# Decoder layer with pooled-gated mixer, top-4 expert feed-forward and gated projection

A Trainium2 kernel in raw Bass, and a series of changes to it. Each change is traced through the code, then its result is given.

The kernel runs one layer over 512 prompt tokens and 32 sample tokens, held as five row tiles: a window-pooling and spatial-gating mixer, a router that picks four experts per token, the expert feed-forward, and a gated tail with a final norm. Before the expert phase, tensor-engine results pass through a list of jobs that rotates over four pairs of PSUM banks, and `s_job` and `s_emptied` count filled and emptied jobs. In the expert phase the gpsimd engine gathers token rows by indirect DMA, the sync engine streams weight chunks through the six slots of `raw`, the scalar engine makes each chunk's high part, and the vector or gpsimd engine makes its low part. The tensor engine multiplies both parts, and the results are scattered back to DRAM. Each engine runs its own instruction stream, and counting semaphores order the accesses to shared buffers, some of them between instructions of one engine.

## The inputs

The reference program's inputs, by name, type and shape:

~~~text
x_prompt: float32 [1, 512, 1024]
x_sample: float32 [8, 4, 1024]
state_pool: float32 [1, 8, 15, 512]
p_prompt: float32 [1, 1, 512, 256]
p_sample: float32 [1, 8, 4, 256]
norm_mix: float32 [1, 1024]
w_in: float32 [1, 1024, 1536]
w_pool: float32 [1, 4, 128, 128]
pool_scale: float32 [1, 4, 128]
sgu_ln_g: float32 [1, 4, 128]
sgu_ln_b: float32 [1, 4, 128]
sgu_w: float32 [1, 4, 128, 128]
sgu_b: float32 [1, 4, 128]
w_out: float32 [1, 1024, 1024]
norm_ffn: float32 [1, 1024]
w_router: float32 [1, 1024, 32]
b_router: float32 [1, 32]
w_up: float32 [1, 32, 1024, 2048]
b_up: float32 [1, 32, 2048]
w_down: float32 [1, 32, 1024, 1024]
b_down: float32 [1, 32, 1024]
w_ple_gate: float32 [1, 1024, 1024]
w_ple_proj: float32 [1, 256, 1024]
norm_final: float32 [1024]
~~~

## The kernel

This version passes the check below. Parts that the changes do not touch are left out, as marked.

~~~python
from contextlib import ExitStack
import concourse.bass as bass
from concourse import mybir
F32 = mybir.dt.float32
F32R = mybir.dt.float32r
I32 = mybir.dt.int32
U32 = mybir.dt.uint32
ALU = mybir.AluOpType
ACT = mybir.ActivationFunctionType
AX = mybir.AxisListType
P = 128
RING = 6
SPLIT = 3
UP_CHUNKS = 8
DN_CHUNKS = 4
STEP_CHUNKS = UP_CHUNKS + DN_CHUNKS
POOL_LO = (4, 10)
NO_ROW = 4096
def build(nc, x_prompt, x_sample, state_pool, p_prompt, p_sample, norm_mix, w_in, w_pool, pool_scale,
          sgu_ln_g, sgu_ln_b, sgu_w, sgu_b, w_out, norm_ffn, w_router, b_router, w_up, b_up, w_down,
          b_down, w_ple_gate, w_ple_proj, norm_final,
          y_prompt, y_sample, new_pool_prompt, new_pool_sample, new_sgu_v):
    SEQ, D = x_prompt.shape[1:]
    DB, DS = x_sample.shape[:2]
    NS = DB * DS
    T = SEQ + NS
    TT = SEQ // P + 1
    LAST = TT - 1
    NT = [P] * LAST + [NS]
    PW = state_pool.shape[3]
    PB = state_pool.shape[2]
    G = PW // P
    WINDOWS = (2, 4, 8, 16)
    KD = D // P
    IN = w_in.shape[2]
    SG = (IN - PW) // 2
    E = w_router.shape[2]
    FF = w_down.shape[2]
    TOPK = 4
    PD = w_ple_proj.shape[1]
    KP = PD // P
    OVER = T * TOPK // P - 1
    NBLK = E + OVER + 2
    LEAD = 16
    SB = LEAD + DS
    EXT = LEAD + SEQ + DB * SB
    NORM_EPS, LN_EPS = 1e-6, 1e-5
    LIMIT, ALPHA = 7.0, 1.702
    xn_dram = nc.dram_tensor("xn_rows", [T, D], F32, kind="Internal").ap()
    y4_dram = nc.dram_tensor("expert_rows", [T * TOPK, D], F32, kind="Internal").ap()
# ... lines 51 to 53 left out
    with ctx:
        def sb(name, shape, dt=F32, scope=ctx):
            return scope.enter_context(nc.sbuf_tensor(name, shape, dt))
        def sem(name):
            return ctx.enter_context(nc.semaphore(name))
# ... lines 59 to 186 left out
        STORES = 3 + DB
        YB = 3
        ps = ctx.enter_context(nc.psum_tensor("ps", [P, 8, 512], F32))
        JOBS = [(("xT", t), "A") for t in range(TT)] + [(("misc", 0), "V"), (("blockw", 0), "V")]
# ... lines 191 to 202 left out
        JOB = {name: n for n, (name, _) in enumerate(JOBS)}
        EMPTIED = {}
        for n, (name, who) in enumerate(JOBS):
            EMPTIED[name] = sum(w == who for _, w in JOBS[:n + 1])
        TOTAL = {who: sum(w == who for _, w in JOBS) for who in "AV"}
        s_job = sem("job_filled")
        s_emptied = {"A": sem("job_emptied_act"), "V": sem("job_emptied_dve")}
        def bank(name, b=0):
            return ps[:, 2 * (JOB[name] % 4) + b, :]
        def banks(name):
            n = 2 * (JOB[name] % 4)
            return ps[:, n:n + 2, :]
        def job_free(pe, name):
            n = JOB[name]
            if n >= 4:
                old, who = JOBS[n - 4]
                pe.wait_ge(s_emptied[who], EMPTIED[old])
        def job_filled(eng, name):
            eng.wait_ge(s_job, JOB[name] + 1)
        ld = {n: sem("ld_" + n) for n in (
            "x gain w_in_v w_in_z small pool_w state sgu ln w_out gain2 router bias ple p gate gain_f".split())}
# ... lines 224 to 236 left out
        s_v = sem("v_normed")
        s_ext0 = sem("ext_zeroed")
        s_sum = sem("window_sums")
        s_diff = sem("diffs")
        s_mix = sem("mix_written")
        s_pad = sem("mix_padded")
        s_xrow = [sem(f"xn_rows_stored_{t}") for t in range(TT)]
        s_top = sem("tops")
        s_exp = sem("exps")
        s_mask = sem("masks")
        s_route = sem("routing_ready")
        s_bias = sem("bias_split")
        s_out = sem("outputs_stored")
# ... lines 250 to 278 left out
        s_gate = sem("gate_sigmoid")
        s_x3 = sem("x3_ready")
        s_sq3 = sem("squares3")
        s_var3 = sem("var3_ready")
        s_rstd3 = sem("rstd3_ready")
        s_orow = sem("out_rows_ready")
        s_ost = [sem("out_rows_stored_even"), sem("out_rows_stored_odd")]
        s_tchain = sem("tail_chain")
        gu = ps[:, 0:4, :].rearrange("p a b -> p (a b)")
        dn = ps[:, 4:6, :].rearrange("p a b -> p (a b)")
        tp = ps[:, 6:8, :].rearrange("p a b -> p (a b)")
        slot_sum = ps[:, 4, 0:1]
        LOS = {"V": [sum(c % STEP_CHUNKS not in POOL_LO for c in range(s)) for s in range(2 * STEP_CHUNKS + 1)],
               "P": [sum(c % STEP_CHUNKS in POOL_LO for c in range(s)) for s in range(2 * STEP_CHUNKS + 1)]}
        PER = {"V": STEP_CHUNKS - len(POOL_LO), "P": len(POOL_LO)}
        def lo_by(s):
            return "P" if s % STEP_CHUNKS in POOL_LO else "V"
        def wait_lo(eng, J, s):
            who = lo_by(s)
            eng.wait_ge(s_lo[who], PER[who] * J + LOS[who][s] + 1)
        def wait_hi(eng, J, s):
            eng.wait_ge(s_hi, STEP_CHUNKS * J + s + 1)
        def wait_landed(eng, J, s):
            eng.wait_ge(ring[s % RING], 32 * J + 16 * (s // RING) + 16)
        def tail_gate(act, t):
            act.wait_ge(s_gmm, t + 1)
            if t >= 2:
                act.wait_ge(s_x3, t - 1)
            act.activation(gate[:, t % 2, :], ps[:, 2 * (t % 2):2 * (t % 2) + 2, :].rearrange("p a n -> p (a n)"),
                           ACT.Sigmoid).then_inc(s_gate, 1)
            act.wait_ge(s_x3, t + 1)
            if t >= 1:
                act.wait_ge(s_sq3, t)
            act.activation(junk_t[:], resid[:, t, :], ACT.Square, accum_out=sq3[:, t:t + 1]).then_inc(s_sq3, 1)
        def gate_product(pe, t):
            pe.wait_ge(s_x2T, t + 1)
            pe.wait_ge(ld["gate"], 32)
            if t >= 2:
                pe.wait_ge(s_gate, t - 1)
            for k in range(KD):
                for b in range(2):
                    mm = pe.matmul(ps[:, 2 * (t % 2) + b, :], x2T[:, t % 2, k, :], gate_w[:, k, b * 512:(b + 1) * 512],
                                   start=(k == 0), stop=(k == KD - 1))
            mm.then_inc(s_gmm, 1)
        block = ctx.enter_context(nc.Block())
        @block.sync
        def _(sp):
            for t in range(LAST):
                sp.dma_start(resid[:, t, :], x_prompt[0, t * P:(t + 1) * P, :]).then_inc(ld["x"], 16)
            sp.wait_ge(s_resid0, 1)
            sp.dma_start(resid[0:NS, LAST, :], x_sample.rearrange("b s d -> (b s) d")).then_inc(ld["x"], 16)
            w_in_v = w_in.rearrange("a (k p) n -> p (a k) n", p=P)
            for k in range(0, KD, 2):
                sp.dma_start(w_in_sb[:, k:k + 2, PW + SG:], w_in_v[:, k:k + 2, PW + SG:]).then_inc(ld["w_in_v"], 16)
            for k in range(0, KD, 2):
                sp.dma_start(w_in_sb[:, k:k + 2, 0:PW + SG], w_in_v[:, k:k + 2, 0:PW + SG]).then_inc(ld["w_in_z"], 16)
            sp.wait_ge(s_job, JOB[("z", 2 * G - 1)] + 1)
            sp.dma_start(w_out_sb[:], w_out.rearrange("a (k p) n -> p (a k) n", p=P)).then_inc(ld["w_out"], 16)
            for t in range(TT):
                sp.wait_ge(s_xn, TT + t + 1)
                sp.dma_start(xn_dram[t * P:t * P + NT[t], :], xn[0:NT[t], t % 2, :]).then_inc(s_xrow[t], 16)
            sp.wait_ge(s_job, JOB[("out", LAST)] + 1)
            def raw_free(J, s):
                if isinstance(J, int):
                    if STEP_CHUNKS * J + s >= RING:
                        wait_hi(sp, J, s - RING)
                        wait_lo(sp, J, s - RING)
                    return
                who = lo_by(s - RING)
                hi = sp.to_reg(J * STEP_CHUNKS + (s - RING + 1))
                lo = sp.to_reg(J * PER[who] + (LOS[who][s - RING] + 1))
                sp.wait_ge(s_job, JOB[("out", LAST)] + 1)
                sp.wait_ge(s_hi, hi)
                sp.wait_ge(s_lo[who], lo)
            def load_up(J, s, e, c):
                raw_free(J, s)
                sp.dma_start(raw[:, s % RING, :], up_dram[bass.ds(e * UP_CHUNKS + c, 1), :, :].rearrange(
                    "a p n -> p (a n)")).then_inc(ring[s % RING], 16)
            def load_dn(J, s, e, c):
                raw_free(J, s)
                sp.dma_start(raw[:, s % RING, :].rearrange("p (j n) -> p j n", j=2),
                             dn_dram[bass.ds(e * DN_CHUNKS + c, 1), :, :, :].rearrange(
                                 "a p j n -> p (a j) n")).then_inc(ring[s % RING], 16)
            def step(J, e_up, e_dn):
                for c in range(UP_CHUNKS):
                    load_up(J, UP_CHUNKS + c, e_up, c)
                for c in range(DN_CHUNKS):
                    load_dn(J, 2 * UP_CHUNKS + c, e_dn, c)
            for c in range(UP_CHUNKS):
                load_up(0, c, 0, c)
            with sp.Fori(0, E - 1) as J:
                step(J, J + 1, J)
            sp.wait_ge(s_route, 1)
            n_over = sp.value_load(over_i[0:1, 0:1], min_val=0, max_val=OVER)
            with sp.Fori(0, OVER) as b:
# ... lines 374 to 378 left out
            for c in range(DN_CHUNKS):
                load_dn(n_over + (E - 1), UP_CHUNKS + c, e_dn, c)
            sp.wait_ge(s_y, n_over + E)
            sp.dma_start(gain_f[:], norm_final.partition_broadcast(P)).then_inc(ld["gain_f"], 16)
            gate_v = w_ple_gate.rearrange("a (k p) n -> p (a k) n", p=P)
# ... lines 384 to 387 left out
            for t in range(TT):
                if t >= YB:
                    sp.wait_ge(s_comb, t - YB + 1)
                sp.dma_start(raw[0:NT[t], 2 * (t % YB):2 * (t % YB) + 2, :].rearrange("p a n -> p (a n)"),
                             y4[t * P:t * P + NT[t], :]).then_inc(s_yk[t % YB], 16)
            for t in range(TT):
                sp.wait_ge(s_orow, t + 1)
                dst = y_prompt[0, t * P:(t + 1) * P, :] if t < LAST else y_sample.rearrange("b s d -> (b s) d")
                sp.dma_start(dst, out_rows[0:NT[t], t % 2, :]).then_inc(s_ost[t % 2], 16)
            sp.wait_ge(s_ost[0], 16 * ((TT + 1) // 2))
            sp.wait_ge(s_ost[1], 16 * (TT // 2))
            sp.wait_ge(s_out, 16 * STORES)
        @block.gpsimd
        def _(pool):
            chain = [0]
            def link(ins):
                chain[0] += 1
                ins.then_inc(s_pchain, 1)
                pool.wait_ge(s_pchain, chain[0])
            pool.memset(resid[:, LAST, :], 0.0).then_inc(s_resid0, 1)
            pool.memset(half_neg[:], -0.5).then_inc(s_const, 1)
            link(pool.memset(ident[:], 0.0))
# ... lines 410 to 469 left out
                                   ALU.pow).then_inc(s_lnr, 1)
            pool.wait_ge(s_lnr, TT)
            for t in range(TT):
                pool.wait_ge(s_var, TT + t + 1)
                pool.tensor_tensor(rstd2[:, t:t + 1], var2[:, t:t + 1], half_neg[:, 0:1], ALU.pow).then_inc(s_rstd, 1)
            pool.wait_ge(s_route, 1)
            for t in range(TT):
                pool.wait_ge(s_xrow[t], 16)
            pool.wait_ge(s_out, 16 * STORES)
            pool.wait_ge(s_emptied["A"], TOTAL["A"])
            pool.memset(x_rows[:], 0.0).then_inc(s_moe, 1)
            pool.wait_ge(s_moe, 1)
            last_token = pool.to_reg(T - 1)
            last_row = pool.to_reg(T * TOPK - 1)
            def gather(u):
                found, used = (u + 1, u) if isinstance(u, int) else (pool.to_reg(u + 1), pool.to_reg(u))
                pool.wait_ge(s_moe, 1)
                pool.wait_ge(s_rows, found)
                if not (isinstance(u, int) and u == 0):
                    pool.wait_ge(s_xtp, used)
                pool.indirect_dma_start(x_rows[:], None, xn_dram[:, :],
                                        bass.IndirectOffsetOnAxis(ap=token_of[:, 0:1], axis=0),
                                        bounds_check=last_token, oob_is_err=False).then_inc(s_gather, 16)
            def scatter(u, col):
                ready = u + 1 if isinstance(u, int) else pool.to_reg(u + 1)
                pool.wait_ge(s_moe, 1)
                pool.wait_ge(s_y, ready)
                pool.indirect_dma_start(y4_dram[:, :], bass.IndirectOffsetOnAxis(ap=rows[:, col:col + 1], axis=0),
                                        y_rows[:], None,
                                        bounds_check=last_row, oob_is_err=False).then_inc(s_scat, 16)
            def lo_part(J, s):
                wait_hi(pool, J, s)
                pool.tensor_tensor(w_lo[:, s % SPLIT, :], raw[:, s % RING, :], w_hi[:, s % SPLIT, :].bitcast(F32),
                                   ALU.subtract).then_inc(s_lo["P"], 1)
            def swish(u):
                pool.wait_ge(s_sig, u + 1)
                pool.tensor_tensor(sig[:], glu[:], sig[:], ALU.mult).then_inc(s_gs, 1)
            def step(J, scatters=True):
                for x in range(STEP_CHUNKS):
                    s = UP_CHUNKS + x
                    if x == 7:
                        gather(J + 2)
                        if scatters:
                            scatter(J - 1, 3)
                    if lo_by(s) == "P":
                        lo_part(J, s)
                swish(J + 1)
            gather(0)
            for s in range(UP_CHUNKS):
                if lo_by(s) == "P":
                    lo_part(0, s)
            gather(1)
            swish(0)
            step(0, scatters=False)
            with pool.Fori(1, E - 1) as J:
                step(J)
            n_over = pool.value_load(over_i[0:1, 0:1], min_val=0, max_val=OVER)
            with pool.Fori(0, OVER) as b:
                with pool.If(b < n_over):
                    step(b + (E - 1))
            for x in range(DN_CHUNKS):
                if lo_by(UP_CHUNKS + x) == "P":
# ... lines 532 to 538 left out
        def _(act):
# ... lines 540 to 587 left out
            act.wait_ge(s_v, TT)
            act.dma_start(new_sgu_v.rearrange("a b s c -> (a b s) c"), v_sb[0:NS, LAST, :]).then_inc(s_out, 16)
            act.wait_ge(s_mix, G + TT)
            act.wait_ge(s_out, 16 * STORES)
            for i in range(2):
                act.dma_start(bias_raw[i * E:(i + 1) * E, 0:2 * FF], b_up[0]).then_inc(ld["bias"], 16)
                act.dma_start(bias_raw[i * E:(i + 1) * E, 2 * FF:], b_down[0]).then_inc(ld["bias"], 16)
            act.dma_start(w_proj_sb[:], w_ple_proj.rearrange("a (k p) n -> p (a k) n", p=P)).then_inc(ld["ple"], 16)
            act.dma_start(p_sb[:, 0:LAST, :], p_prompt[0, 0].rearrange("(t p) n -> p t n", p=P)).then_inc(ld["p"], 16)
            act.wait_ge(s_p0, 1)
            act.dma_start(p_sb[0:NS, LAST, :], p_sample.rearrange("a b s n -> (a b s) n")).then_inc(ld["p"], 16)
            def square2(t):
                act.wait_ge(s_emptied["V"], EMPTIED[("out", t)])
                act.wait_ge(s_sq, TT + t)
                act.activation(junk[:], resid[:, t, :], ACT.Square, accum_out=sq2[:, t:t + 1]).then_inc(s_sq, 1)
            square2(0)
            for t in range(TT):
                if t + 1 < TT:
                    square2(t + 1)
                if t >= 2:
                    act.wait_ge(s_job, JOB[("logits", t - 2)] + 1)
                job_filled(act, ("h2T", t))
                act.activation(h2T[:, t % 2, :, :], banks(("h2T", t)).rearrange("p a (b n) -> p (a b) n", n=P),
# ... lines 611 to 621 left out
            for t in range(TT):
                job_filled(act, ("ple", t))
                act.activation(ple[:, t, :], banks(("ple", t)).rearrange("p a n -> p (a n)"),
                               ACT.Copy).then_inc(s_emptied["A"], 1)
            act.wait_ge(s_route, 1)
            def hi_part(J, s):
                wait_landed(act, J, s)
                if not (isinstance(J, int) and STEP_CHUNKS * J + s < SPLIT):
                    act.wait_ge(s_chunk, STEP_CHUNKS * J + s - SPLIT + 1)
                act.activation(w_hi[:, s % SPLIT, :], raw[:, s % RING, :], ACT.Copy).then_inc(s_hi, 1)
            def xT_high(u):
                act.wait_ge(s_xtp, u + 1)
                act.activation(xT_hi[:].rearrange("p k n -> p (k n)"), tp, ACT.Copy).then_inc(s_xhi, 1)
            def aT_high(u):
                act.wait_ge(s_atp, u + 1)
                act.activation(aT_hi[:].rearrange("p k n -> p (k n)"), tp, ACT.Copy).then_inc(s_ahi, 1)
            def sigmoid(u):
                act.wait_ge(s_glu, u + 1)
                act.activation(sig[:], glu[:], ACT.Sigmoid, scale=ALPHA).then_inc(s_sig, 1)
            def y_out(u, chunks):
                act.wait_ge(s_chunk, chunks)
                if not (isinstance(u, int) and u == 0):
                    act.wait_ge(s_scat, 16 * u)
                act.activation(y_rows[:], dn, ACT.Copy).then_inc(s_y, 1)
            def step(J, has_y=True):
                for x in range(STEP_CHUNKS):
                    hi_part(J, UP_CHUNKS + x)
                    if x == 2 and has_y:
                        y_out(J - 1, STEP_CHUNKS * J + UP_CHUNKS)
                    if x == 4:
                        aT_high(J)
                    if x == 10:
                        sigmoid(J + 1)
                xT_high(J + 2)
            act.wait_ge(s_moe, 1)
            for s in range(2):
                hi_part(0, s)
            xT_high(0)
            for s in range(2, UP_CHUNKS):
                hi_part(0, s)
            sigmoid(0)
            xT_high(1)
            step(0, has_y=False)
            with act.Fori(1, E - 1) as J:
                step(J)
            n_over = act.value_load(over_i[0:1, 0:1], min_val=0, max_val=OVER)
            with act.Fori(0, OVER) as b:
                with act.If(b < n_over):
                    step(b + (E - 1))
            hi_part(n_over + (E - 1), UP_CHUNKS)
# ... lines 672 to 687 left out
        def _(pe):
            pe.wait_ge(s_ident, 1)
            def transposes(name, src):
                job_free(pe, name)
                for k in range(KD):
                    mm = pe.transpose(bank(name, k // 4)[:, (k % 4) * P:(k % 4 + 1) * P], src[:, k * P:(k + 1) * P], ident[:])
                mm.then_inc(s_job, 1)
            for t in range(TT):
                pe.wait_ge(s_xn, t + 1)
# ... lines 697 to 704 left out
            for g in range(G):
                pe.transpose(bank(name, 1)[:, g * n:(g + 1) * n], state_sb[0:n, g * P:(g + 1) * P], ident[0:n, 0:n])
            pe.transpose(bank(name, 1)[:, G * n:G * n + G], scale4[:], ident[0:G, 0:G]).then_inc(s_job, 1)
            name = ("blockw", 0)
            job_free(pe, name)
            pe.wait_ge(s_chain, 1)
            pe.wait_ge(s_emptied["V"], EMPTIED[("misc", 0)])
            for h in range(G):
                mm = pe.matmul(bank(name)[0:NS, h * DS:(h + 1) * DS], rep[0:DS, :], wsT[0:DS, h, 0:DS], start=True, stop=True)
            mm.then_inc(s_job, 1)
            pe.wait_ge(ld["w_in_v"], 16 * (KD // 2))
            pe.wait_ge(s_emptied["A"], EMPTIED[("xT", LAST)])
            for t in range(TT):
                name = ("v", t)
                job_free(pe, name)
                for k in range(KD):
                    mm = pe.matmul(bank(name), actsT[:, k, t * P:(t + 1) * P], w_in_sb[:, k, PW + SG:],
                                   start=(k == 0), stop=(k == KD - 1))
                mm.then_inc(s_job, 1)
            pe.wait_ge(ld["w_in_z"], 16 * (KD // 2))
            for m in range(2 * G):
                name = ("z", m)
                job_free(pe, name)
                for k in range(KD):
                    w = w_in_sb[:, k, m * P:(m + 1) * P]
                    pe.matmul(bank(name), w, actsT[:, k, 0:SEQ], start=(k == 0), stop=(k == KD - 1))
                    mm = pe.matmul(bank(name, 1)[:, 0:NS], w, actsT[:, k, SEQ:T], start=(k == 0), stop=(k == KD - 1))
                mm.then_inc(s_job, 1)
            name = ("newpool", 0)
            job_free(pe, name)
# ... lines 735 to 737 left out
            for g in range(G):
                mm = pe.transpose(bank(name, 1)[0:NS, g * P:(g + 1) * P], new_cols[:, g, :], ident[:])
            mm.then_inc(s_job, 1)
            pe.wait_ge(ld["pool_w"], 16)
            for g in range(G):
# ... lines 743 to 745 left out
                pe.matmul(bank(name), w_pool_sb[:, g, :], diff[:, 0:SEQ], start=True, stop=True)
                pe.matmul(bank(name, 1)[:, 0:NS], w_pool_sb[:, g, :], diff[:, SEQ:T], start=True, stop=True).then_inc(s_job, 1)
            pe.wait_ge(s_emptied["V"], EMPTIED[("blockw", 0)])
            for t in range(TT):
# ... lines 750 to 752 left out
                for h in range(G):
                    v = v_sb[0:NT[t], t, h * P:(h + 1) * P]
                    w = wsT[:, h, :] if t < LAST else block_w[0:NS, h, :]
                    mm = pe.matmul(bank(name)[:, h * NT[t]:(h + 1) * NT[t]], v, w, start=True, stop=True)
                mm.then_inc(s_job, 1)
            pe.wait_ge(ld["w_out"], 16)
            pe.wait_ge(s_mix, G + TT)
            pe.wait_ge(s_pad, 1)
            pe.wait_ge(ld["router"], 32)
            pe.wait_ge(s_const, 14)
            for i in range(TT + 2):
                if i < TT:
                    name = ("out", i)
                    job_free(pe, name)
                    for b in range(2):
                        for k in range(KD):
                            mm = pe.matmul(bank(name, b), actsT[:, k, i * P:(i + 1) * P], w_out_sb[:, k, b * 512:(b + 1) * 512],
                                           start=(k == 0), stop=(k == KD - 1))
                    mm.then_inc(s_job, 1)
                if 0 <= i - 1 < TT:
                    pe.wait_ge(s_xn, TT + i)
                    transposes(("h2T", i - 1), xn[:, (i - 1) % 2, :])
                if 0 <= i - 2 < TT:
# ... lines 776 to 780 left out
                    for k in range(KD):
                        mm = pe.matmul(bank(name)[:, 0:E], h2T[:, t % 2, k, :], w_router_sb[:, k, :], start=False, stop=(k == KD - 1))
                    mm.then_inc(s_job, 1)
            name = ("rank", 0)
            job_free(pe, name)
# ... lines 786 to 792 left out
            for t in range(TT):
                mm = pe.matmul(bank(name, 1)[:, 0:E], ones[:], mask[:, t, :], start=(t == 0), stop=(t == LAST))
            mm.then_inc(s_job, 1)
            pe.wait_ge(ld["ple"], 16)
            pe.wait_ge(ld["p"], 32)
            for t in range(TT):
                name = ("pT", t)
                job_free(pe, name)
                for k in range(KP):
                    mm = pe.transpose(bank(name)[:, k * P:(k + 1) * P], p_sb[:, t, k * P:(k + 1) * P], ident[:])
                mm.then_inc(s_job, 1)
            for t in range(TT):
                name = ("ple", t)
                job_free(pe, name)
                pe.wait_ge(s_emptied["A"], EMPTIED[("pT", t)])
                for b in range(2):
                    for k in range(KP):
                        mm = pe.matmul(bank(name, b), pT[:, k, t * P:(t + 1) * P], w_proj_sb[:, k, b * 512:(b + 1) * 512],
                                       start=(k == 0), stop=(k == KP - 1))
                mm.then_inc(s_job, 1)
            pe.wait_ge(s_emptied["A"], TOTAL["A"])
            pe.wait_ge(s_emptied["V"], TOTAL["V"])
            def slots(u):
                pe.wait_ge(s_picks, u + 1)
                if not (isinstance(u, int) and u == 0):
                    pe.wait_ge(s_rows, u)
                if not (isinstance(u, int) and u <= 2):
                    pe.wait_ge(s_y, u - 2)
                for t in range(TT):
                    mm = pe.matmul(slot_sum, picks[:, t, :], tok_slot[:, 1, t:t + 1], start=(t == 0), stop=(t == LAST))
                mm.then_inc(s_rowps, 1)
            def x_transposes(u):
                pe.wait_ge(s_gather, 16 * u + 16)
                if not (isinstance(u, int) and u <= 1):
                    pe.wait_ge(s_alo, u - 1)
                elif u == 1:
                    pe.wait_ge(s_xlo, 1)
                for k in range(KD):
                    mm = pe.transpose(tp[:, k * P:(k + 1) * P], x_rows[:, k * P:(k + 1) * P], ident[:])
                mm.then_inc(s_xtp, 1)
            def a_transposes(u):
                pe.wait_ge(s_act, u + 1)
                pe.wait_ge(s_xlo, u + 2)
                for k in range(KD):
                    mm = pe.transpose(tp[:, k * P:(k + 1) * P], lin[:, k * P:(k + 1) * P], ident[:])
                mm.then_inc(s_atp, 1)
            def bias(out, oh, lo, hi):
                for c in range(lo, hi, 512):
                    pe.matmul(out[:, c - lo:c - lo + 512], oh[:], bias_hl[:, c:c + 512], start=True, stop=False,
                              skip_group_check=True)
# ... lines 843 to 855 left out
            def up_start(u):
                pe.wait_ge(s_xhi, u + 1)
                pe.wait_ge(s_xlo, u + 1)
                pe.wait_ge(s_oh, u + 1)
                if not (isinstance(u, int) and u == 0):
                    pe.wait_ge(s_lin, u)
                    pe.wait_ge(s_glu, u)
                bias(gu, oh_up, 0, 2 * FF)
            def up_chunk(J, s, c):
                products(J, s, gu, [(xT_hi[:, c, :], xT_lo[:, c, :], 0, 2 * FF)], c == UP_CHUNKS - 1)
            def dn_start(u, found):
                pe.wait_ge(s_ahi, u + 1)
                pe.wait_ge(s_alo, u + 1)
                pe.wait_ge(s_oh, u + 2)
                pe.wait_ge(s_rows, found)
                if not (isinstance(u, int) and u == 0):
                    pe.wait_ge(s_y, u)
                bias(dn, oh_dn, 2 * FF, 2 * FF + D)
            def dn_chunk(J, s, c):
                products(J, s, dn, [(aT_hi[:, 2 * c + j, :], aT_lo[:, 2 * c + j, :], j * D, D) for j in range(2)],
                         c == DN_CHUNKS - 1)
            def step(J):
                up_start(J + 1)
                for c in range(UP_CHUNKS):
                    up_chunk(J, UP_CHUNKS + c, c)
                    if c == 1:
                        a_transposes(J)
                    if c == 3:
                        slots(J + 2)
                for c in range(DN_CHUNKS):
                    if c == 0:
                        dn_start(J, J + 3)
                    dn_chunk(J, 2 * UP_CHUNKS + c, c)
                    if c == 0:
                        x_transposes(J + 2)
# ... lines 891 to 894 left out
            for c in range(UP_CHUNKS):
                up_chunk(0, c, c)
                if c == 3:
                    slots(1)
            x_transposes(1)
            step(0)
            with pe.Fori(1, E - 1) as J:
                step(J)
            n_over = pe.value_load(over_i[0:1, 0:1], min_val=0, max_val=OVER)
            with pe.Fori(0, OVER) as b:
                with pe.If(b < n_over):
                    step(b + (E - 1))
            J = n_over + (E - 1)
            a_transposes(J)
            dn_start(J, J + 2)
            for c in range(DN_CHUNKS):
                dn_chunk(J, UP_CHUNKS + c, c)
            pe.wait_ge(s_y, n_over + E)
            for t in range(TT):
                pe.wait_ge(s_comb, t + 1)
# ... lines 915 to 924 left out
        def _(dve):
            chain = [0]
            def link(ins):
                chain[0] += 1
                ins.then_inc(s_chain, 1)
                dve.wait_ge(s_chain, chain[0])
# ... lines 931 to 964 left out
            def layernorm_stats(t):
                n = NT[t]
                dve.wait_ge(s_emptied["A"], EMPTIED[("v", t)])
                for h in range(G):
                    ins = dve.bn_stats(stats[0:n, h, :], v_sb[0:n, t, h * P:(h + 1) * P])
                link(ins)
                for h in range(G):
                    ins = dve.bn_aggr(mean_var[0:n, t, h, :], stats[0:n, h, :])
                link(ins)
                dve.tensor_scalar(ln_var[0:n, t, :], mean_var[0:n, t, :, 1], LN_EPS, None, ALU.add).then_inc(s_lnv, 1)
# ... lines 975 to 982 left out
                def new(a):
                    return a.rearrange("p (b s) -> p b s", b=DB)[:, :, LEAD:]
# ... lines 985 to 987 left out
            def pool_out(g):
                name = ("pool", g)
                job_filled(dve, name)
                dve.tensor_scalar(actsT[:, g, 0:SEQ], bank(name), scaleT[:, g:g + 1], None, ALU.mult).then_inc(s_mix, 1)
                dve.tensor_scalar(actsT[:, g, SEQ:T], bank(name, 1)[:, 0:NS], scaleT[:, g:g + 1], None,
                                  ALU.mult).then_inc(s_emptied["V"], 1)
# ... lines 994 to 1009 left out
                link(dve.tensor_tensor(v, v, ln_g[0:n, :], ALU.mult))
                dve.tensor_tensor(v, v, ln_b[0:n, :], ALU.add).then_inc(s_v, 1)
            for t in range(TT):
                name = ("gating", t)
                n = NT[t]
                job_filled(dve, name)
                dve.wait_ge(s_mix, G + t)
                got = gated[:, 0:G * n].rearrange("p (h n) -> p h n", h=G)
                src = bank(name)[:, 0:G * n]
                if t < LAST:
                    add = dve.tensor_tensor(got, src.rearrange("p (h n) -> p h n", h=G), sgu_bias[:], ALU.add)
                    add.then_inc(s_emptied["V"], 1)
                else:
# ... lines 1023 to 1025 left out
                            src[:, h * n:(h + 1) * n].rearrange("p (b s) -> p b s", b=DB),
                            sgu_bias[:, h:h + 1, 0:DS].to_broadcast([P, DB, DS]), ALU.add)
                    add.then_inc(s_emptied["V"], 1)
                dve.wait_ge(s_emptied["V"], EMPTIED[name])
                dve.tensor_tensor(actsT[:, G:2 * G, t * P:t * P + n], got, uT[:, :, t * P:t * P + n],
                                  ALU.mult).then_inc(s_mix, 1)
            dve.wait_ge(s_mix, G + TT)
            dve.memset(p_sb[:, LAST, :], 0.0).then_inc(s_p0, 1)
            def logits_top(t):
                name = ("logits", t)
                job_filled(dve, name)
                dve.tensor_copy(logits[:, t, :], bank(name)[:, 0:E]).then_inc(s_emptied["V"], 1)
                dve.wait_ge(s_emptied["V"], EMPTIED[name])
                link(dve.max(top8[:, t, :], logits[:, t, :]))
                link(dve.max_index(top_i[:, t, :], top8[:, t, :], logits[:, t, :]))
                dve.tensor_scalar(neg_max[:, t:t + 1], top8[:, t, 0:1], -1.0, None, ALU.mult).then_inc(s_top, 1)
                link(dve.tensor_copy(top_f[:, t, :], top_i[:, t, 0:TOPK]))
                link(dve.tensor_tensor(chosen[:, t, :, :],
                                       expert_iota[:].rearrange("p (o e) -> p o e", o=1).to_broadcast([P, TOPK, E]),
                                       top_f[:, t, :].rearrange("p (k o) -> p k o", o=1).to_broadcast([P, TOPK, E]),
                                       ALU.is_equal))
                dve.tensor_reduce(mask[0:NT[t], t, :], chosen[0:NT[t], t, :, :].rearrange("p k e -> p e k"), AX.X,
                                  ALU.add).then_inc(s_mask, 1)
            dve.wait_ge(ld["gain2"], 16)
            dve.wait_ge(s_const, 14)
            for i in range(TT + 2):
# ... lines 1052 to 1060 left out
                if i < TT:
                    dve.wait_ge(s_sq, TT + i + 1)
                    dve.tensor_scalar(var2[:, i:i + 1], sq2[:, i:i + 1], 1.0 / D, NORM_EPS, ALU.mult, ALU.add).then_inc(s_var, 1)
                    dve.wait_ge(s_rstd, TT + i + 1)
                    if i >= 2:
                        job_filled(dve, ("h2T", i - 2))
                        dve.wait_ge(s_xrow[i - 2], 16)
                    dve.scalar_tensor_tensor(out=xn[:, i % 2, :], in0=resid[:, i, :], scalar=rstd2[:, i:i + 1], in1=gain2[:],
                                             op0=ALU.mult, op1=ALU.mult).then_inc(s_xn, 1)
            name = ("rank", 0)
            job_filled(dve, name)
            dve.tensor_copy(count[:], bank(name, 1)[:, 0:E])
            dve.tensor_copy(rank[:].rearrange("p t e -> p (t e)"), bank(name)[:, 0:TT * E]).then_inc(s_emptied["V"], 1)
# ... lines 1074 to 1087 left out
            def by_tile(a):
                return a.rearrange("p (o e) -> p o e", o=1).to_broadcast([P, TT, E])
# ... lines 1090 to 1109 left out
            dve.memset(bias_hl[2 * E:P, :].bitcast(F32), 0.0).then_inc(s_bias, 1)
            dve.wait_ge(s_exp, TT)
            link(dve.reciprocal(exp_rcp[:], exp_sum[:]))
            dve.tensor_tensor(topw[:], exps[:], exp_rcp[:].rearrange("p (t o) -> p t o", o=1).to_broadcast([P, TT, TOPK]), ALU.mult).then_inc(s_route, 1)
            dve.wait_ge(s_emptied["A"], TOTAL["A"])
            dve.wait_ge(s_moe, 1)
            LINKS = 5 + 2 + 1
            moe = {"base": 0, "n": 0}
            def mlink(ins):
                moe["n"] += 1
                ins.then_inc(s_chain, 1)
                dve.wait_ge(s_chain, moe["base"] + moe["n"])
            def find(u):
                mlink(dve.tensor_scalar(same_block[:], block_of[:], cur_block[:, 0:1], None, ALU.is_equal))
                mlink(dve.tensor_tensor(in_block[:], pos_row[:],
                                        same_block[:].rearrange("p (o t) e -> p o t e", o=1).to_broadcast([P, 2, TT, E]), ALU.mult))
                mlink(dve.tensor_reduce(tok_slot[:], in_block[:], AX.X, ALU.add))
                for t in range(TT):
                    ins = dve.tensor_scalar(picks[:, t, :], slot1[:], tok_slot[:, 0, t:t + 1], None, ALU.is_equal)
                ins.then_inc(s_picks, 1)
                mlink(dve.scalar_tensor_tensor(out=junk_b[:], in0=block_iota[:], scalar=cur_block[:, 0:1], in1=block_expert[:],
                                               op0=ALU.is_equal, op1=ALU.mult, accum_out=cur_expert[:]))
                mlink(dve.tensor_scalar(cur_block[:], cur_block[:], 1.0, None, ALU.add))
            def row_numbers(u):
                dve.wait_ge(s_rowps, u + 1)
                if not (isinstance(u, int) and u == 0):
                    dve.wait_ge(s_gather, 16 * u)
                mlink(dve.tensor_copy(rows_tmp[:], rows[:, 0:3]))
                dve.tensor_copy(rows[:, 1:4], rows_tmp[:])
                mlink(dve.tensor_scalar(rows[:, 0:1], slot_sum, float(NO_ROW), None, ALU.add))
                dve.tensor_scalar(token_of[:], rows[:, 0:1], 2, None, ALU.logical_shift_right).then_inc(s_rows, 1)
            def bias_picks(u):
                mlink(dve.tensor_copy(oh_dn[:], oh_up[:].bitcast(F32)))
                dve.tensor_scalar(oh_up[:], bias_row[:, 0:1].to_broadcast([P, P]), cur_expert[:, 0:1], None,
                                  ALU.is_equal).then_inc(s_oh, 1)
            def lo_part(J, s):
                wait_hi(dve, J, s)
                dve.tensor_tensor(w_lo[:, s % SPLIT, :], raw[:, s % RING, :], w_hi[:, s % SPLIT, :].bitcast(F32),
                                  ALU.subtract).then_inc(s_lo["V"], 1)
            def xT_low(u):
                dve.wait_ge(s_xhi, u + 1)
                dve.tensor_tensor(xT_lo[:].rearrange("p k n -> p (k n)"), tp, xT_hi[:].rearrange("p k n -> p (k n)").bitcast(F32),
                                  ALU.subtract).then_inc(s_xlo, 1)
            def aT_low(u):
                dve.wait_ge(s_ahi, u + 1)
                dve.tensor_tensor(aT_lo[:].rearrange("p k n -> p (k n)"), tp, aT_hi[:].rearrange("p k n -> p (k n)").bitcast(F32),
                                  ALU.subtract).then_inc(s_alo, 1)
            def clamps(u, chunks):
                dve.wait_ge(s_chunk, chunks)
                dve.tensor_scalar(glu[:], gu[:, 0:FF], LIMIT, None, ALU.min).then_inc(s_glu, 1)
                dve.tensor_scalar(lin[:], gu[:, FF:], LIMIT, -LIMIT, ALU.min, ALU.max).then_inc(s_lin, 1)
            def activation(u):
                dve.wait_ge(s_gs, u + 1)
                dve.wait_ge(s_lin, u + 1)
                dve.scalar_tensor_tensor(out=lin[:], in0=lin[:], scalar=1.0, in1=sig[:], op0=ALU.add,
                                         op1=ALU.mult).then_inc(s_act, 1)
            def step(J):
                moe["n"] = 0
                for x in range(STEP_CHUNKS):
                    s = UP_CHUNKS + x
                    if x == 1:
                        find(J + 2)
                    if lo_by(s) == "V":
                        lo_part(J, s)
                    if x == 4:
                        aT_low(J)
                    if x == 6:
                        row_numbers(J + 2)
                    if x == 10:
                        clamps(J + 1, STEP_CHUNKS * J + 2 * UP_CHUNKS)
                activation(J + 1)
                bias_picks(J + 2)
                xT_low(J + 2)
                assert moe["n"] == LINKS
# ... lines 1184 to 1202 left out
            activation(0)
            bias_picks(1)
            xT_low(1)
            before_steps = moe["base"] + moe["n"]
            moe["base"] = before_steps
            step(0)
            with dve.Fori(1, E - 1) as J:
                moe["base"] = J * LINKS + before_steps
                step(J)
            n_over = dve.value_load(over_i[0:1, 0:1], min_val=0, max_val=OVER)
            with dve.Fori(0, OVER) as b:
                with dve.If(b < n_over):
                    moe["base"] = (b + (E - 1)) * LINKS + before_steps
                    step(b + (E - 1))
            J = n_over + (E - 1)
# ... lines 1218 to 1225 left out
            def tlink(ins):
                tail[0] += 1
                ins.then_inc(s_tchain, 1)
                dve.wait_ge(s_tchain, tail[0])
            def combine(t):
                n = NT[t]
                dve.wait_ge(s_yk[t % YB], 16 * (t // YB + 1))
                x = resid[0:n, t, :]
                yk = raw[0:n, 2 * (t % YB):2 * (t % YB) + 2, :].rearrange("p a (b d) -> p (a b) d", d=D)
                for k in range(TOPK):
                    ins = dve.scalar_tensor_tensor(out=x, in0=yk[:, k, :], scalar=topw[0:n, t, k:k + 1], in1=x,
                                                   op0=ALU.mult, op1=ALU.add)
                    if k < TOPK - 1:
                        tlink(ins)
                ins.then_inc(s_comb, 1)
            def finish(t):
# ... lines 1242 to 1244 left out
                tlink(dve.tensor_tensor(g, g, ple[:, t, :], ALU.mult))
                dve.tensor_tensor(resid[:, t, :], resid[:, t, :], g, ALU.add).then_inc(s_x3, 1)
                dve.wait_ge(s_sq3, t + 1)
                dve.tensor_scalar(var3[:, t:t + 1], sq3[:, t:t + 1], 1.0 / D, NORM_EPS, ALU.mult, ALU.add).then_inc(s_var3, 1)
                dve.wait_ge(s_rstd3, t + 1)
                if t >= 2:
                    dve.wait_ge(s_ost[t % 2], 16 * (t // 2))
                dve.scalar_tensor_tensor(out=out_rows[:, t % 2, :], in0=resid[:, t, :], scalar=rstd3[:, t:t + 1], in1=gain_f[:],
                                         op0=ALU.mult, op1=ALU.mult).then_inc(s_orow, 1)
            for t in range(TT):
                combine(t)
                if t >= 2:
                    finish(t - 2)
            finish(LAST - 1)
            finish(LAST)
_INS = ["x_prompt", "x_sample", "state_pool", "p_prompt", "p_sample", "norm_mix", "w_in", "w_pool", "pool_scale",
        "sgu_ln_g", "sgu_ln_b", "sgu_w", "sgu_b", "w_out", "norm_ffn", "w_router", "b_router", "w_up", "b_up",
        "w_down", "b_down", "w_ple_gate", "w_ple_proj", "norm_final"]
_OUTS = [(1, 512, 1024), (8, 4, 1024), (1, 1, 15, 512), (1, 8, 15, 512), (1, 8, 4, 512)]
def kernel(**inputs):
# ... lines 1265 to 1270 left out
    for name in _INS:
        a = _np.ascontiguousarray(inputs[name])
        arrays[f"in_{name}_dram"] = a
        args.append(nc.dram_tensor(f"in_{name}_dram", a.shape, _mybir.dt.from_np(a.dtype), kind="ExternalInput").ap())
    for i, shape in enumerate(_OUTS):
        args.append(nc.dram_tensor(f"out_{i}_dram", shape, _mybir.dt.from_np(_np.dtype("float32")), kind="ExternalOutput").ap())
# ... lines 1277 to 1280 left out
~~~

## The check

Each version is built for the chip and then run in the instruction-level simulator with its race detector on. The run must end, and the outputs must be finite and agree with the reference within bounds. A version can fail by a data race (a PSUM bank conflict among them), a semaphore race, a deadlock, NaN or inf, wrong values, a read of memory that it has not written, or a refusal by the build. The simulator fills memory that was never written with NaN and refuses most reads of bytes that still belong to an earlier tile.

## Change 1, to the kernel above

~~~diff
--- before.py
+++ after.py
@@ -240,7 +240,7 @@
         s_diff = sem("diffs")
         s_mix = sem("mix_written")
         s_pad = sem("mix_padded")
-        s_xrow = [sem(f"xn_rows_stored_{t}") for t in range(TT)]
+        s_xrow = sem("xn_rows_stored")
         s_top = sem("tops")
         s_exp = sem("exps")
         s_mask = sem("masks")
@@ -282,7 +282,7 @@
         s_var3 = sem("var3_ready")
         s_rstd3 = sem("rstd3_ready")
         s_orow = sem("out_rows_ready")
-        s_ost = [sem("out_rows_stored_even"), sem("out_rows_stored_odd")]
+        s_ost = sem("out_rows_stored")
         s_tchain = sem("tail_chain")
         gu = ps[:, 0:4, :].rearrange("p a b -> p (a b)")
         dn = ps[:, 4:6, :].rearrange("p a b -> p (a b)")
@@ -336,7 +336,7 @@
             sp.dma_start(w_out_sb[:], w_out.rearrange("a (k p) n -> p (a k) n", p=P)).then_inc(ld["w_out"], 16)
             for t in range(TT):
                 sp.wait_ge(s_xn, TT + t + 1)
-                sp.dma_start(xn_dram[t * P:t * P + NT[t], :], xn[0:NT[t], t % 2, :]).then_inc(s_xrow[t], 16)
+                sp.dma_start(xn_dram[t * P:t * P + NT[t], :], xn[0:NT[t], t % 2, :]).then_inc(s_xrow, 16)
             sp.wait_ge(s_job, JOB[("out", LAST)] + 1)
             def raw_free(J, s):
                 if isinstance(J, int):
@@ -345,11 +345,11 @@
                         wait_lo(sp, J, s - RING)
                     return
                 who = lo_by(s - RING)
-                hi = sp.to_reg(J * STEP_CHUNKS + (s - RING + 1))
-                lo = sp.to_reg(J * PER[who] + (LOS[who][s - RING] + 1))
-                sp.wait_ge(s_job, JOB[("out", LAST)] + 1)
+                hi = sp.snap(J * STEP_CHUNKS + (s - RING + 1))
+                lo = sp.snap(J * PER[who] + (LOS[who][s - RING] + 1))
                 sp.wait_ge(s_hi, hi)
                 sp.wait_ge(s_lo[who], lo)
+                sp.wait_ge(s_job, JOB[("out", LAST)] + 1)
             def load_up(J, s, e, c):
                 raw_free(J, s)
                 sp.dma_start(raw[:, s % RING, :], up_dram[bass.ds(e * UP_CHUNKS + c, 1), :, :].rearrange(
@@ -393,9 +393,8 @@
             for t in range(TT):
                 sp.wait_ge(s_orow, t + 1)
                 dst = y_prompt[0, t * P:(t + 1) * P, :] if t < LAST else y_sample.rearrange("b s d -> (b s) d")
-                sp.dma_start(dst, out_rows[0:NT[t], t % 2, :]).then_inc(s_ost[t % 2], 16)
-            sp.wait_ge(s_ost[0], 16 * ((TT + 1) // 2))
-            sp.wait_ge(s_ost[1], 16 * (TT // 2))
+                sp.dma_start(dst, out_rows[0:NT[t], t % 2, :]).then_inc(s_ost, 16)
+            sp.wait_ge(s_ost, 16 * TT)
             sp.wait_ge(s_out, 16 * STORES)
         @block.gpsimd
         def _(pool):
@@ -473,8 +472,7 @@
                 pool.wait_ge(s_var, TT + t + 1)
                 pool.tensor_tensor(rstd2[:, t:t + 1], var2[:, t:t + 1], half_neg[:, 0:1], ALU.pow).then_inc(s_rstd, 1)
             pool.wait_ge(s_route, 1)
-            for t in range(TT):
-                pool.wait_ge(s_xrow[t], 16)
+            pool.wait_ge(s_xrow, 16 * TT)
             pool.wait_ge(s_out, 16 * STORES)
             pool.wait_ge(s_emptied["A"], TOTAL["A"])
             pool.memset(x_rows[:], 0.0).then_inc(s_moe, 1)
@@ -482,18 +480,16 @@
             last_token = pool.to_reg(T - 1)
             last_row = pool.to_reg(T * TOPK - 1)
             def gather(u):
-                found, used = (u + 1, u) if isinstance(u, int) else (pool.to_reg(u + 1), pool.to_reg(u))
-                pool.wait_ge(s_moe, 1)
-                pool.wait_ge(s_rows, found)
+                pool.wait_ge(s_rows, u + 1)
                 if not (isinstance(u, int) and u == 0):
-                    pool.wait_ge(s_xtp, used)
+                    pool.wait_ge(s_xtp, u)
+                pool.wait_ge(s_route, 1)
                 pool.indirect_dma_start(x_rows[:], None, xn_dram[:, :],
                                         bass.IndirectOffsetOnAxis(ap=token_of[:, 0:1], axis=0),
                                         bounds_check=last_token, oob_is_err=False).then_inc(s_gather, 16)
             def scatter(u, col):
-                ready = u + 1 if isinstance(u, int) else pool.to_reg(u + 1)
-                pool.wait_ge(s_moe, 1)
-                pool.wait_ge(s_y, ready)
+                pool.wait_ge(s_y, u + 1)
+                pool.wait_ge(s_route, 1)
                 pool.indirect_dma_start(y4_dram[:, :], bass.IndirectOffsetOnAxis(ap=rows[:, col:col + 1], axis=0),
                                         y_rows[:], None,
                                         bounds_check=last_row, oob_is_err=False).then_inc(s_scat, 16)
@@ -1064,7 +1060,7 @@
                     dve.wait_ge(s_rstd, TT + i + 1)
                     if i >= 2:
                         job_filled(dve, ("h2T", i - 2))
-                        dve.wait_ge(s_xrow[i - 2], 16)
+                        dve.wait_ge(s_xrow, 16 * (i - 1))
                     dve.scalar_tensor_tensor(out=xn[:, i % 2, :], in0=resid[:, i, :], scalar=rstd2[:, i:i + 1], in1=gain2[:],
                                              op0=ALU.mult, op1=ALU.mult).then_inc(s_xn, 1)
             name = ("rank", 0)
@@ -1113,7 +1109,7 @@
             dve.tensor_tensor(topw[:], exps[:], exp_rcp[:].rearrange("p (t o) -> p t o", o=1).to_broadcast([P, TT, TOPK]), ALU.mult).then_inc(s_route, 1)
             dve.wait_ge(s_emptied["A"], TOTAL["A"])
             dve.wait_ge(s_moe, 1)
-            LINKS = 5 + 2 + 1
+            LINKS = 5 + 2
             moe = {"base": 0, "n": 0}
             def mlink(ins):
                 moe["n"] += 1
@@ -1139,7 +1135,7 @@
                 mlink(dve.tensor_scalar(rows[:, 0:1], slot_sum, float(NO_ROW), None, ALU.add))
                 dve.tensor_scalar(token_of[:], rows[:, 0:1], 2, None, ALU.logical_shift_right).then_inc(s_rows, 1)
             def bias_picks(u):
-                mlink(dve.tensor_copy(oh_dn[:], oh_up[:].bitcast(F32)))
+                dve.tensor_copy(oh_dn[:], oh_up[:].bitcast(F32))
                 dve.tensor_scalar(oh_up[:], bias_row[:, 0:1].to_broadcast([P, P]), cur_expert[:, 0:1], None,
                                   ALU.is_equal).then_inc(s_oh, 1)
             def lo_part(J, s):
@@ -1248,7 +1244,7 @@
                 dve.tensor_scalar(var3[:, t:t + 1], sq3[:, t:t + 1], 1.0 / D, NORM_EPS, ALU.mult, ALU.add).then_inc(s_var3, 1)
                 dve.wait_ge(s_rstd3, t + 1)
                 if t >= 2:
-                    dve.wait_ge(s_ost[t % 2], 16 * (t // 2))
+                    dve.wait_ge(s_ost, 16 * (t - 1))
                 dve.scalar_tensor_tensor(out=out_rows[:, t % 2, :], in0=resid[:, t, :], scalar=rstd3[:, t:t + 1], in1=gain_f[:],
                                          op0=ALU.mult, op1=ALU.mult).then_inc(s_orow, 1)
             for t in range(TT):
~~~

The edit gives the `xn_dram` stores and the output stores one semaphore each, rewrites the waits in `raw_free`, `gather` and `scatter`, and unlinks the `oh_dn` copy in `bias_picks`. Two things are to be checked: whether `oh_up` is overwritten only after that copy has read it, and whether each intermediate `s_xrow` or `s_ost` threshold proves that the store from the reused slot has landed.

In `bias_picks` the line `dve.tensor_copy(oh_dn[:], oh_up[:].bitcast(F32))` reads all of `oh_up`, and the next DVE instruction writes all of it. The copy increments nothing and no wait stands between the two, while `LINKS = 5 + 2` matches the five links of `find` and the two of `row_numbers`. This unordered write is one fault, but `bias_picks` belongs to the expert steps, which DVE reaches after its `xn` loop.

In that loop `xn[:, i % 2, :]` gives two slots. DVE fills slot 0 at `i` = 0 and slot 1 at `i` = 1. Each `s_xn` increment lets SP issue a store, and SP does not wait for one store before the next. At `i` = 2, `dve.wait_ge(s_xrow, 16 * (i - 1))` asks for 16 with stores 0 and 1 both able to be in flight.

The Trainium skill's DMA page has each of 16 engines add 1 as its own share lands. Eight engines finished with both stores and eight with neither make 16, so DVE can overwrite slot 0 while store 0 still reads it. `finish` repeats this on `s_ost`, later still.

Verdict: it fails with a semaphore race.

Result: the version failed with a semaphore race.

~~~text
SemaphoreRace: DVE (I-3379) waits for semaphore $139 xn_rows_stored >= 16, which can be met by SP (I-69) (incremented it to 16) and also by SP (I-71) (incremented it to 32): on hardware the wait may pass after either.
~~~

## Change 2, to the kernel above

~~~diff
--- before.py
+++ after.py
@@ -282,7 +282,7 @@
         s_var3 = sem("var3_ready")
         s_rstd3 = sem("rstd3_ready")
         s_orow = sem("out_rows_ready")
-        s_ost = [sem("out_rows_stored_even"), sem("out_rows_stored_odd")]
+        s_ost = sem("out_rows_stored")
         s_tchain = sem("tail_chain")
         gu = ps[:, 0:4, :].rearrange("p a b -> p (a b)")
         dn = ps[:, 4:6, :].rearrange("p a b -> p (a b)")
@@ -393,9 +393,8 @@
             for t in range(TT):
                 sp.wait_ge(s_orow, t + 1)
                 dst = y_prompt[0, t * P:(t + 1) * P, :] if t < LAST else y_sample.rearrange("b s d -> (b s) d")
-                sp.dma_start(dst, out_rows[0:NT[t], t % 2, :]).then_inc(s_ost[t % 2], 16)
-            sp.wait_ge(s_ost[0], 16 * ((TT + 1) // 2))
-            sp.wait_ge(s_ost[1], 16 * (TT // 2))
+                sp.dma_start(dst, out_rows[0:NT[t], t % 2, :]).then_inc(s_ost, 16)
+            sp.wait_ge(s_ost, 16 * TT)
             sp.wait_ge(s_out, 16 * STORES)
         @block.gpsimd
         def _(pool):
@@ -1248,7 +1247,7 @@
                 dve.tensor_scalar(var3[:, t:t + 1], sq3[:, t:t + 1], 1.0 / D, NORM_EPS, ALU.mult, ALU.add).then_inc(s_var3, 1)
                 dve.wait_ge(s_rstd3, t + 1)
                 if t >= 2:
-                    dve.wait_ge(s_ost[t % 2], 16 * (t // 2))
+                    dve.wait_ge(s_ost, 16 * (t - 1))
                 dve.scalar_tensor_tensor(out=out_rows[:, t % 2, :], in0=resid[:, t, :], scalar=rstd3[:, t:t + 1], in1=gain_f[:],
                                          op0=ALU.mult, op1=ALU.mult).then_inc(s_orow, 1)
             for t in range(TT):
~~~

The edit replaces the even and odd output-store semaphores by a single `s_ost` and rescales the waits on it. Two things are to be checked: whether `s_ost` at `16 * (t - 1)` in `finish` proves that the store of tile `t - 2` has finished reading its `out_rows` slot, and whether the closing wait for `16 * TT` covers every output store.

`TT` is 512 / 128 + 1 = 5, and `out_rows[:, t % 2, :]` gives tiles 0 and 2 the same slot. DVE raises `s_orow` in `finish(0)` and `finish(1)`, and SP issues each store after `sp.wait_ge(s_orow, t + 1)` without waiting for the store before it. When DVE stands in `finish(2)` at `dve.wait_ge(s_ost, 16 * (t - 1))`, which asks for 16, the stores of tiles 0 and 1 can both be in flight.

Both stores have 128 rows and run on 16 DMA engines. The Trainium skill's DMA page says that each engine adds 1 when its own share has landed. Eight engines finished with both stores and eight with neither give 8 × 2 = 16. DVE then rewrites slot 0 while half of tile 0's store is still outstanding.

The closing `sp.wait_ge(s_ost, 16 * TT)` asks for 80. Five stores of 16 reach 80 only when every share has landed, so that wait does cover all of them. The intermediate count proves nothing about one particular store.

Verdict: it fails with a semaphore race.

Result: the version failed with a semaphore race.

~~~text
SemaphoreRace: DVE (I-3980) waits for semaphore $193 out_rows_stored >= 16, which can be met by SP (I-595) (incremented it to 16) and also by SP (I-597) (incremented it to 32): on hardware the wait may pass after either.
~~~

## Change 3, to the kernel above

~~~diff
--- before.py
+++ after.py
@@ -282,7 +282,7 @@
         s_var3 = sem("var3_ready")
         s_rstd3 = sem("rstd3_ready")
         s_orow = sem("out_rows_ready")
-        s_ost = [sem("out_rows_stored_even"), sem("out_rows_stored_odd")]
+        s_ost = sem("out_rows_stored")
         s_tchain = sem("tail_chain")
         gu = ps[:, 0:4, :].rearrange("p a b -> p (a b)")
         dn = ps[:, 4:6, :].rearrange("p a b -> p (a b)")
@@ -393,9 +393,8 @@
             for t in range(TT):
                 sp.wait_ge(s_orow, t + 1)
                 dst = y_prompt[0, t * P:(t + 1) * P, :] if t < LAST else y_sample.rearrange("b s d -> (b s) d")
-                sp.dma_start(dst, out_rows[0:NT[t], t % 2, :]).then_inc(s_ost[t % 2], 16)
-            sp.wait_ge(s_ost[0], 16 * ((TT + 1) // 2))
-            sp.wait_ge(s_ost[1], 16 * (TT // 2))
+                sp.dma_start(dst, out_rows[0:NT[t], t % 2, :]).then_inc(s_ost, 16)
+            sp.wait_ge(s_ost, 16 * TT)
             sp.wait_ge(s_out, 16 * STORES)
         @block.gpsimd
         def _(pool):
@@ -1113,7 +1112,7 @@
             dve.tensor_tensor(topw[:], exps[:], exp_rcp[:].rearrange("p (t o) -> p t o", o=1).to_broadcast([P, TT, TOPK]), ALU.mult).then_inc(s_route, 1)
             dve.wait_ge(s_emptied["A"], TOTAL["A"])
             dve.wait_ge(s_moe, 1)
-            LINKS = 5 + 2 + 1
+            LINKS = 5 + 2
             moe = {"base": 0, "n": 0}
             def mlink(ins):
                 moe["n"] += 1
@@ -1139,7 +1138,7 @@
                 mlink(dve.tensor_scalar(rows[:, 0:1], slot_sum, float(NO_ROW), None, ALU.add))
                 dve.tensor_scalar(token_of[:], rows[:, 0:1], 2, None, ALU.logical_shift_right).then_inc(s_rows, 1)
             def bias_picks(u):
-                mlink(dve.tensor_copy(oh_dn[:], oh_up[:].bitcast(F32)))
+                dve.tensor_copy(oh_dn[:], oh_up[:].bitcast(F32))
                 dve.tensor_scalar(oh_up[:], bias_row[:, 0:1].to_broadcast([P, P]), cur_expert[:, 0:1], None,
                                   ALU.is_equal).then_inc(s_oh, 1)
             def lo_part(J, s):
@@ -1248,7 +1247,7 @@
                 dve.tensor_scalar(var3[:, t:t + 1], sq3[:, t:t + 1], 1.0 / D, NORM_EPS, ALU.mult, ALU.add).then_inc(s_var3, 1)
                 dve.wait_ge(s_rstd3, t + 1)
                 if t >= 2:
-                    dve.wait_ge(s_ost[t % 2], 16 * (t // 2))
+                    dve.wait_ge(s_ost, 16 * (t - 1))
                 dve.scalar_tensor_tensor(out=out_rows[:, t % 2, :], in0=resid[:, t, :], scalar=rstd3[:, t:t + 1], in1=gain_f[:],
                                          op0=ALU.mult, op1=ALU.mult).then_inc(s_orow, 1)
             for t in range(TT):
~~~

The edit merges the two output-store semaphores into one `s_ost` and takes the `oh_dn` copy in `bias_picks` out of the chain, with `LINKS` lowered to match. Two things are to be checked: whether `s_ost` at `16 * (t - 1)` proves that the store from the reused `out_rows` slot has landed, and whether `oh_up` is overwritten only after the copy has read it.

`finish(0)` and `finish(1)` raise `s_orow` to 2, so SP can have the stores of tiles 0 and 1 in flight when `finish(2)` waits for `s_ost` at 16. Each of 16 DMA engines adds 1 per store as its share lands. Eight engines done with both stores and eight with neither also make 16, so slot 0 of `out_rows` is not proved free. DVE reaches this wait in the tail, after all expert steps, so it is the later of two faults.

In `bias_picks` the line `dve.tensor_copy(oh_dn[:], oh_up[:].bitcast(F32))` reads the whole of `oh_up`. The next DVE instruction, `dve.tensor_scalar` with output `oh_up[:]`, writes the whole of it. `LINKS = 5 + 2` agrees with the five links of `find` and the two of `row_numbers`, so the assertion holds, but the copy now raises no count and nothing waits for it.

The Trainium skill's VectorE page says that the flush between Vector instructions is no data-visibility fence. Issue order alone stands between the read and the write of `oh_up`, and the write is unsynchronized with the copy.

Verdict: it fails with a data race.

Result: the version failed with a data race.

~~~text
RaceCondition: Single-core race (core 0)
WRITE(oh_up) without proper synchronization with prior op READ(oh_up) which is DVE instruction #241, but this WRITE is only synchronized with DVE instructions through #240.
Prior Instruction I-3539 : DVE TensorCopy wait:S[dve_chain]>=77 out=[dt.float32r@oh_dn_set:[[128, 128], [1, 128]]] in=[dt.float32@oh_up_set:[[128, 128], [1, 128]]] 
Current Instruction I-3540 : DVE TensorScalarPtr out=[dt.float32r@oh_up_set:[[128, 128], [1, 128]]] in=[dt.float32@bias_row_set:[[1, 128], [0, 128]], dt.float32@cur_expert_set:[[1, 128], [1, 1]]] op0=AluOpType.is_equal reverse0=False op1=AluOpType.bypass reverse1=False apply_transpose=False is_tensor_scalar_addr=False is_scalar_tensor_tensor=False is_tensor_tensor_scan=False negate_second_output=False  update:S[bias_picks_ready]++1
~~~

## Change 4, to the kernel above

~~~diff
--- before.py
+++ after.py
@@ -482,18 +482,16 @@
             last_token = pool.to_reg(T - 1)
             last_row = pool.to_reg(T * TOPK - 1)
             def gather(u):
-                found, used = (u + 1, u) if isinstance(u, int) else (pool.to_reg(u + 1), pool.to_reg(u))
-                pool.wait_ge(s_moe, 1)
-                pool.wait_ge(s_rows, found)
+                pool.wait_ge(s_rows, u + 1)
                 if not (isinstance(u, int) and u == 0):
-                    pool.wait_ge(s_xtp, used)
+                    pool.wait_ge(s_xtp, u)
+                pool.wait_ge(s_route, 1)
                 pool.indirect_dma_start(x_rows[:], None, xn_dram[:, :],
                                         bass.IndirectOffsetOnAxis(ap=token_of[:, 0:1], axis=0),
                                         bounds_check=last_token, oob_is_err=False).then_inc(s_gather, 16)
             def scatter(u, col):
-                ready = u + 1 if isinstance(u, int) else pool.to_reg(u + 1)
-                pool.wait_ge(s_moe, 1)
-                pool.wait_ge(s_y, ready)
+                pool.wait_ge(s_y, u + 1)
+                pool.wait_ge(s_route, 1)
                 pool.indirect_dma_start(y4_dram[:, :], bass.IndirectOffsetOnAxis(ap=rows[:, col:col + 1], axis=0),
                                         y_rows[:], None,
                                         bounds_check=last_row, oob_is_err=False).then_inc(s_scat, 16)
~~~

The edit passes expressions in `u` straight to the waits of `gather` and `scatter`, and replaces their `s_moe` waits by later waits on `s_route`. Two things are to be checked: whether the `x_rows` memset is complete before any `gather` writes that buffer, and whether the `s_rows`, `s_xtp` and `s_y` thresholds keep their values when `u` is a loop variable.

`pool.memset(x_rows[:], 0.0).then_inc(s_moe, 1)` clears the buffer once, and the next line of the gpsimd program is `pool.wait_ge(s_moe, 1)`. Every `gather`, from `gather(0)` on, is issued by that same program after the wait, so the memset is complete before any indirect DMA writes `x_rows`. The removed waits asked again for a count already reached. `s_route` at 1 is awaited ahead of the memset too, so its new place cannot block.

For an integer `u`, the old `found` and `used` were `u + 1` and `u`, the numbers now written. In the loop, `step(J)` calls `gather(J + 2)` and `scatter(J - 1, 3)`, so the waits ask for `s_rows` at J + 3, `s_xtp` at J + 2 and `s_y` at J.

These are expressions of the loop variable, the form that `swish` already uses in `pool.wait_ge(s_sig, u + 1)`. J + 3 covers row numbers through block J + 2, J + 2 covers the transposes that read `x_rows` through block J + 1, and J covers `y_out` through block J - 1. Each threshold keeps its value.

Verdict: it passes the check.

Result: the version passed the check.

## Change 5, to the kernel above

~~~diff
--- before.py
+++ after.py
@@ -491,9 +491,8 @@
                                         bass.IndirectOffsetOnAxis(ap=token_of[:, 0:1], axis=0),
                                         bounds_check=last_token, oob_is_err=False).then_inc(s_gather, 16)
             def scatter(u, col):
-                ready = u + 1 if isinstance(u, int) else pool.to_reg(u + 1)
-                pool.wait_ge(s_moe, 1)
-                pool.wait_ge(s_y, ready)
+                pool.wait_ge(s_y, u + 1)
+                pool.wait_ge(s_route, 1)
                 pool.indirect_dma_start(y4_dram[:, :], bass.IndirectOffsetOnAxis(ap=rows[:, col:col + 1], axis=0),
                                         y_rows[:], None,
                                         bounds_check=last_row, oob_is_err=False).then_inc(s_scat, 16)
~~~

The edit makes `scatter` wait on `s_y` with the expression `u + 1` directly, and replaces its `s_moe` wait by a later wait on `s_route`. Two things are to be checked: whether the `s_y` wait holds each scatter until `y_out(u)` has written `y_rows`, for integer and loop-variable `u`, and whether all that `s_moe` guarded still precedes the first scatter.

`y_out` ends with `act.activation(y_rows[:], dn, ACT.Copy).then_inc(s_y, 1)`, once per block. On the scalar engine `step(0, has_y=False)` skips it and `step(J)` calls `y_out` for block J - 1, which raises `s_y` to J. On gpsimd `step(0, scatters=False)` issues no scatter and `step(J)` calls `scatter(J - 1, 3)`, so `pool.wait_ge(s_y, u + 1)` asks for J.

With an integer `u` that is a plain number. With the loop variable it is an expression, as in `pool.wait_ge(s_sig, u + 1)` of `swish`. The scatter therefore starts after its block's `y_rows` is written. In the other direction `y_out` waits for `s_scat` at `16 * u` before it overwrites the buffer.

`s_moe` is raised by `pool.memset(x_rows[:], 0.0).then_inc(s_moe, 1)`, and `pool.wait_ge(s_moe, 1)` follows directly. The waits on `s_route`, `s_xrow`, `s_out` and `s_emptied["A"]` stand ahead of that memset. All of them precede the first scatter in the same instruction stream, so the second `s_moe` wait guarded nothing more, and `s_route` at 1 is already met.

Verdict: it passes the check.

Result: the version passed the check.

## Change 6, to the kernel above

~~~diff
--- before.py
+++ after.py
@@ -521,7 +521,8 @@
             gather(1)
             swish(0)
             step(0, scatters=False)
-            with pool.Fori(1, E - 1) as J:
+            step(1)
+            with pool.Fori(2, E - 1) as J:
                 step(J)
             n_over = pool.value_load(over_i[0:1, 0:1], min_val=0, max_val=OVER)
             with pool.Fori(0, OVER) as b:
@@ -662,7 +663,8 @@
             sigmoid(0)
             xT_high(1)
             step(0, has_y=False)
-            with act.Fori(1, E - 1) as J:
+            step(1)
+            with act.Fori(2, E - 1) as J:
                 step(J)
             n_over = act.value_load(over_i[0:1, 0:1], min_val=0, max_val=OVER)
             with act.Fori(0, OVER) as b:
@@ -898,7 +900,8 @@
                     slots(1)
             x_transposes(1)
             step(0)
-            with pe.Fori(1, E - 1) as J:
+            step(1)
+            with pe.Fori(2, E - 1) as J:
                 step(J)
             n_over = pe.value_load(over_i[0:1, 0:1], min_val=0, max_val=OVER)
             with pe.Fori(0, OVER) as b:
@@ -1206,7 +1209,9 @@
             before_steps = moe["base"] + moe["n"]
             moe["base"] = before_steps
             step(0)
-            with dve.Fori(1, E - 1) as J:
+            moe["base"] = before_steps + LINKS
+            step(1)
+            with dve.Fori(2, E - 1) as J:
                 moe["base"] = J * LINKS + before_steps
                 step(J)
             n_over = dve.value_load(over_i[0:1, 0:1], min_val=0, max_val=OVER)
~~~

The edit takes `step(1)` out of the loop on the gpsimd, scalar, tensor and vector engines, whose loops now begin at 2, while the sync engine's loop stays as it was. Two things are to be checked: whether `moe["base"]` has the right value for the peeled step and the loop after it, and whether the integer branches of `y_out`, `slots` and `x_transposes` keep every needed wait.

`find` makes five links, `row_numbers` two and `bias_picks` one, so each step adds `LINKS` = 8 to `s_chain`. `step(0)` starts from `before_steps` and ends at `before_steps` + 8. The peeled step sets `moe["base"] = before_steps + LINKS`, which is `J * LINKS + before_steps` for J = 1. `step` resets `moe["n"]`, so its first link waits for `before_steps` + 9, the count that this link itself produces. The loop then begins at `before_steps` + 16. Steps 0, 1 and 2 to E - 2 make E - 1, the number that `sp.Fori(0, E - 1)` feeds.

`y_out(0, 20)` takes its integer branch and drops the wait for `s_scat` at 16 × 0 = 0, which any count meets; `s_chunk` stays at 12 + 8 = 20. In `slots(3)`, 3 exceeds 2, so `pe.wait_ge(s_y, u - 2)` remains, at 1, beside `s_rows` at 3.

In `x_transposes(3)`, 3 exceeds 1, so `s_alo` at 2 remains, beside `s_gather` at 64. On gpsimd `gather(3)` still waits for `s_rows` at 4 and `s_xtp` at 3. Every positive threshold at these places is kept.

Verdict: it passes the check.

Result: the version passed the check.
